# A change to a kernel

A Trainium2 kernel in Tile. Each change is traced through the code before it is run; then its result is given, and at the end why.

## The inputs

From the reference program:

~~~python
D_MODEL = 1024
BATCH = 1
SEQ = 1024
DEPTH = 2
GRID_W = 64
CTX_LEN = 256
HEAD_DIM = 64
N_Q_HEADS = 8
N_KV_HEADS = 2
Q_PER_KV = N_Q_HEADS // N_KV_HEADS
ATTN_WIDTH = N_Q_HEADS * HEAD_DIM
KV_WIDTH = N_KV_HEADS * HEAD_DIM
N_FOURIER_GROUPS = 8
FOURIER_GROUP_DIM = 64
FOURIER_WIDTH = N_FOURIER_GROUPS * FOURIER_GROUP_DIM
MIX_WIDTH = ATTN_WIDTH + FOURIER_WIDTH
IN_WIDTH = ATTN_WIDTH + 2 * KV_WIDTH + FOURIER_WIDTH
WINDOW = 128
BLOCK = 128
FFN_HIDDEN = -(-8 * D_MODEL // (3 * 256)) * 256
ROPE_THETA = 10000.0
ROPE_PAIRS_PER_AXIS = HEAD_DIM // 4
RMS_EPS = 1e-6
N_MOD = 6
NEG_INF = -1e30
kernel_name = 'hybrid_fourier_windowed_gqa_dit_block'
_drawn_inputs = setup_inputs
def setup_inputs(seed: int = 0) -> dict:
    key = jax.random.key(seed)
    ks = jax.random.split(key, 17)
    f32 = jnp.float32
    D = D_MODEL
    def nrm(k, shape, s):
        return jax.random.normal(k, shape, f32) * s
    return {
        'x': nrm(ks[0], (BATCH, SEQ, D), 1.0),
        'c': nrm(ks[1], (BATCH, D), 1.0),
        'ctx': nrm(ks[2], (BATCH, CTX_LEN, D), 1.0),
        'c_ctx': nrm(ks[3], (D,), 1.0),
        'w_ada': nrm(ks[4], (DEPTH, D, N_MOD * D), 0.5 * D ** -0.5),
        'b_ada': nrm(ks[5], (DEPTH, N_MOD * D), 0.02),
        'norm_pre_mix': 1.0 + nrm(ks[6], (DEPTH, D), 0.05),
        'norm_post_mix': 1.0 + nrm(ks[7], (DEPTH, D), 0.05),
        'norm_pre_ffn': 1.0 + nrm(ks[8], (DEPTH, D), 0.05),
        'norm_post_ffn': 1.0 + nrm(ks[9], (DEPTH, D), 0.05),
        'w_in': nrm(ks[10], (DEPTH, D, IN_WIDTH), D ** -0.5),
        'w_out': nrm(ks[11], (DEPTH, MIX_WIDTH, D), MIX_WIDTH ** -0.5),
        'w_fourier': nrm(ks[12], (DEPTH, N_FOURIER_GROUPS, FOURIER_GROUP_DIM, FOURIER_GROUP_DIM), FOURIER_GROUP_DIM ** -0.5),
        'sink': nrm(ks[13], (DEPTH, N_Q_HEADS), 0.5),
        'w_gate': nrm(ks[14], (DEPTH, D, FFN_HIDDEN), D ** -0.5),
        'w_up': nrm(ks[15], (DEPTH, D, FFN_HIDDEN), D ** -0.5),
        'w_down': nrm(ks[16], (DEPTH, FFN_HIDDEN, D), FFN_HIDDEN ** -0.5),
    }
def setup_inputs(seed=0):
    import zlib
    import numpy as np
    out = dict(_drawn_inputs(seed))
    spreads = {}
    factors = {'norm_pre_mix': 2.73, 'norm_post_mix': 2.752, 'norm_post_ffn': 2.807, 'sink': 64.0}
    for name, (base, spread) in spreads.items():
        noise = np.random.default_rng([zlib.crc32(name.encode()), seed]).standard_normal(out[name].shape)
        drawn = base * np.exp(spread * noise) if base else spread * noise
        out[name] = __import__('jax').numpy.asarray(drawn.astype(out[name].dtype))
    for name, factor in factors.items():
        out[name] = (out[name] * factor).astype(out[name].dtype)
    return out
~~~

## The kernel

This version passes the check below. Parts that the changes do not touch are left out, as marked.

~~~python
from itertools import chain
import numpy as np
import concourse.bacc as bacc
import concourse.bass as bass
import concourse.tile as tile
from concourse import mybir
from concourse.bass_utils import run_bass_kernel_spmd
F32 = mybir.dt.float32
F32R = mybir.dt.float32r
BF16 = mybir.dt.bfloat16
F16 = mybir.dt.float16
I32 = mybir.dt.int32
# ... lines 13 to 15 left out
L = 2
P = 128
D = 1024
KD = D // P
S = 1024
C = 256
T = C + S
BW = 640
HD = 64
NB = S // P
# ... lines 26 to 36 stand in the diff
def constants():
    f32 = np.float32
    c = np.zeros((P, NCONST), f32)
    c[:, ID0:ID0 + P] = np.eye(P, dtype=f32)
    c[:, ON0:ON0 + P] = 1.0
# ... lines 42 to 55 left out
    row = (pos // 64).astype(f32)
# ... lines 57 to 79 left out
def layout(inputs):
# ... lines 81 to 88 left out
    o["wada"] = w.transpose(0, 3, 1, 5, 6, 4, 2).reshape(L, 3, 2, KD, P, 1024)
    o["cvec"] = np.stack([a["c"][0], a["c_ctx"]]).reshape(2, 2, 4, P).transpose(1, 0, 2, 3).reshape(16, P)
    b = a["b_ada"].reshape(L, 3, 2, KD, P)
    o["bada"] = b.transpose(4, 0, 1, 3, 2).reshape(P, L, 48)
    g = np.stack([a[n] for n in ("norm_pre_mix", "norm_post_mix", "norm_pre_ffn", "norm_post_ffn")], axis=1)
    o["gain"] = g.reshape(L, 4, KD, P).transpose(3, 0, 1, 2)
    w = a["w_in"].reshape(L, KD, P, 10, P)
    w = w[:, :, :, [4, 5, 0, 1, 2, 3, 6, 7, 8, 9], :]
# ... lines 97 to 104 stand in the diff
        s = slice(HD * b, HD * b + HD)
        w[:, s, :, s] = f[:, :, b].transpose(0, 2, 1, 3)
    o["wfour"] = w
    o["sink"] = np.broadcast_to(a["sink"][None], (P, L, 8))
    return o
def mix(*parts):
    live = [[g, 0, n] for g, n in parts]
    while live:
        p = min(live, key=lambda e: e[1] / e[2])
        c = next(p[0], StopIteration)
        if c is StopIteration:
            live.remove(p)
        else:
            p[1] += 1 if c is None else c
def run(*gens):
    for g in gens:
        for _ in g:
            pass
def steps(gen, n):
    for _ in range(n):
        next(gen, None)
def part(gen, n):
    for _ in range(n):
        if next(gen, StopIteration) is StopIteration:
            return
        yield
# ... lines 131 to 133 left out
def cost(m, k, w):
    return m * k * 3 * w / 2400
# ... lines 136 to 143 left out
        for blk in range(1 if ctx else (C + P * self.k1 - 1) // BW + 1):
# ... lines 145 to 152 left out
        s = net.sc.tile([P, 1024], F32, tag="sc", name="score")
# ... lines 154 to 169 left out
        hs = slice(h, h + 1)
# ... lines 171 to 173 left out
        with net.tc.high_priority(offset=AHEAD_OF):
# ... lines 175 to 178 left out
        tp = net.ps.tile([P, 512], F32, tag="ps", name="tp")
# ... lines 180 to 184 left out
        parts = 1 if net.whole else 2
        pt = [net.PT[(net.npt + e) % len(net.PT)][:, 0:256 * n] for e in range(parts)]
        net.npt += parts
        with net.tc.high_priority(offset=AHEAD_OF):
# ... lines 189 to 198 left out
            self.pv = net.ps.tile([P, 384], F32, tag="ps", name="pv")
# ... lines 200 to 220 left out
class Net:
    def __init__(self, tc, pools, io):
        self.tc, self.nc, self.io = tc, tc.nc, io
        nc = self.nc
        (one, self.raw, self.w, self.tmp, self.rp, self.qsp, self.sm, self.sc, self.ps, *self.ar) = pools
        self.X = one.tile([P, KD, T], F32, name="X")
        self.arena = [None, None]
        self.new_arena(0)
        self.A = one.tile([P, 8 * BW + 4], F32, name="A")
# ... lines 230 to 239 left out
        self.Y = self.A[:, 0:8 * BW].rearrange("p (k n) -> p k n", k=KD)
        self.cst = one.tile([P, NCONST - 2 * P], F32, name="cst")
        self.bf = one.tile([P, 3 * P], BF16, name="bf")
        self.half = one.tile([P, KD, 2, 2], F32, name="half")
# ... lines 244 to 246 left out
        self.gain = one.tile([P, L, 4, KD], F32, name="gain")
        self.bf1 = one.tile([P, P], BF16, name="bf1")
        self.sink = one.tile([P, L, 8], BF16, name="sink")
        self.mhalf = one.tile([P, 8], F32, name="mhalf")
        self.mod = [one.tile([P, 3, KD, 2, 2], F32, name=f"mod{l}") for l in range(L)]
        self.scl = [one.tile([P, 4, KD, 2], F32, name=f"scl{l}") for l in range(L)]
        self.fsc = [one.tile([P, 2, KD, 2], F32, name=f"fsc{l}") for l in range(L)]
        self.fpow = [one.tile([P, 2, 1], I32, name=f"fpow{l}") for l in range(L)]
# ... lines 255 to 270 stand in the diff
        nc.sync.dma_start(self.bada[:], io["bada"])
        sink = self.tmp.tile([P, L, 8], F32, tag="t", name="sink0")
        nc.sync.dma_start(sink[:], io["sink"])
        msk = self.tmp.tile([P, 2 * P], F32, tag="t", name="msk")
        nc.sync.dma_start(msk[:], io["const"][:, ML0:NCONST])
        self.ident = self.cst[:, ID0:ID0 + P]
# ... lines 277 to 287 left out
        for i in range(3):
            row = slice(32 * i, 32 * i + 1)
            nc.vector.tensor_copy(self.sink[row], sink[row])
            if i < 2:
                nxt = slice(32 * i + 32, 32 * i + 33)
                part = self.tmp.tile([P, L, 8], BF16, tag="t", name="part")
# ... lines 294 to 309 left out
    def halves(self, i, shape, types, name):
        return [self.ar[i].tile(shape, t, tag=f"half{n}", name=f"{name}{n}") for n, t in enumerate(types)]
    def new_arena(self, i, second=F32R):
        self.arena[i] = self.halves(i, [P, 8 * BW], (F32R, second), f"arena{i}")
        return self.arena[i]
    def both(self, arena, c0=0, c1=BW):
        at = lambda k, i: BW * (2 * (k % 4) + i)
# ... lines 317 to 330 left out
            t = self.ps.tile([P, 512], F32, tag="ps", name="accn")
            yield a, a + h, t[:, 0:h], [(t[:, 0:h], 0, h)]
    def psum(self, w):
        t = self.sc.tile([P, 1024], F32, tag="sc", name="acc")
        if w > 512:
            h = w // 2
            return t[:, 512 - h:512 + h], [(t[:, 512 - h:512], 0, h), (t[:, 512:512 + h], h, w)]
        return t[:, 0:w], [(t[:, 0:w], 0, w)]
    def weight(self, src, w=1024):
        nc = self.nc
        raw = self.raw.tile([P, 1024], F32, tag="raw", name="raw")
        self.loaded = nc.sync.dma_start(raw[:, 0:w], src)
        hi = self.w.tile([P, 1024], F32R, tag="w", name="hi")
        lo = self.w.tile([P, 1024], F32R, tag="w", name="lo")
# ... lines 345 to 348 left out
        nc, one, n = self.nc, float(1 << 23), bits.shape[1]
# ... lines 350 to 357 left out
        ps = self.ps.tile([P, 2 * NP], F32, tag="ps", name="wsum")[:, 0:b - a]
# ... lines 359 to 362 left out
    def norms(self, l):
        for i in range(2 * AHEAD):
            self.start(l, i)
            yield
        self.factor(l, 0, 2 * AHEAD)
# ... lines 368 to 370 left out
    def load(self, l, i):
        raw = [self.raw.tile([P, 1024], F32, tag="raw", name="raw") for _ in range(2)]
        for j in range(2):
            self.loaded = self.nc.sync.dma_start(raw[j][:], self.io[("wgate", "wup")[i % 2]][l, i // 2 + NP * j])
        return raw
    def start(self, l, i):
        raw = self.load(l, i)
# ... lines 378 to 382 left out
    def copy(self, l, i, j, n):
        return self.wc[l, i // 2, i % 2, j].rearrange("p (e n) -> p e n", e=2)[:, :, 0:n]
    def sums(self, l, i, raw, out, keep):
        nc = self.nc
        s = self.sp[l][:, 0, i:i + 1].bitcast(F32)
        made = []
# ... lines 389 to 393 left out
        def parts(j, src):
            hi, lo = out(j)
            nc.scalar.activation(hi, src, AF.Copy, scale=s)
            nc.vector.scalar_tensor_tensor(lo, src, s, hi, op0=ALU.mult, op1=ALU.subtract)
            if keep:
                nc.scalar.dma_start(self.copy(l, i, j, self.WIDE[j])[:, 0], hi)
                made.append((j, lo))
        q = slice(0, 512), slice(512, 1024)
        a11, a12, a21, a22 = raw[0][:, q[0]], raw[0][:, q[1]], raw[1][:, q[0]], raw[1][:, q[1]]
        parts(0, raw[0][:])
# ... lines 404 to 413 stand in the diff
        parts(3, raw[1][:])
        yield
        store()
    def ahead(self, l):
        def out(j):
            t = self.w.tile([P, 2, 1024], F16, tag="w", name="wa")
            return [t[:, e, 0:self.WIDE[j]] for e in range(2)]
        for i in range(2 * AHEAD):
            yield from self.sums(l, i, self.load(l, i), out, True)
    def wino(self, l, i, raw=None):
        tiles = [self.w.tile([P, 2048], F16, tag="w", name="ww") for _ in range(4)]
# ... lines 425 to 448 left out
    def ada(self, l, units, ahead, spare, rest=0.5):
        nc = self.nc
        todo = [(u, q) for u in units for q in range(4)]
        raws, spare = [], list(spare)
        def load():
            if todo:
                u, q = todo.pop(0)
                if spare:
                    raw = spare.pop(0)
                else:
                    raw = self.raw.tile([P, 1024], F32, tag="raw", name="wada")[:].rearrange("p (k n) -> p k n", k=2)
                self.loaded = nc.sync.dma_start(raw, self.io["wada0"][u, q].rearrange("p (k n) -> p k n", k=2))
                raws.append(raw)
        def finish(u, t):
            p2 = self.ps.tile([P, 8], F32, tag="ps", name="ada2")
# ... lines 464 to 478 left out
            ps = self.ps.tile([P, 512], F32, tag="ps", name="ada")
# ... lines 480 to 514 left out
        ps = self.ps.tile([P, P], F32, tag="ps", name="fps")
        nc.tensor.matmul(ps[0:1, :], col, self.ident, start=True, stop=True)
        nc.vector.tensor_reduce(m[0:1, :], ps[0:1, :], axis=AX.X, op=ALU.max)
        ps = self.ps.tile([P, 8], F32, tag="ps", name="fps")
# ... lines 519 to 523 left out
        scl, sh = self.scl[l][:, 2, :, 0:nj], self.mod[l][:, 1, :, 1, 0:nj]
# ... lines 525 to 529 left out
        ps = self.highest(m[:, 2:3])
# ... lines 531 to 533 left out
        for i, src in enumerate((scl, sh)):
            nc.vector.tensor_scalar(self.fsc[l][:, i, :, 0:nj], src, a, None, op0=ALU.mult)
    def modulation(self, l, parts):
        nc, part = self.nc, self.half
# ... lines 538 to 557 left out
    def stats(self, src, w, key):
        nc = self.nc
        s = self.rp.tile([P, BW], F32, tag="r", name="ssq")
        for k in range(KD):
            if k == 0:
                nc.scalar.activation(s[:, 0:w], src(k), AF.Square)
            else:
                t = self.tmp.tile([P, BW], F32, tag="t", name="sq")
                nc.scalar.activation(t[:, 0:w], src(k), AF.Square)
                nc.vector.tensor_tensor(s[:, 0:w], s[:, 0:w], t[:, 0:w], op=ALU.add)
            if k % 2:
                yield
        n = w // P
        ps = self.ps.tile([P, 8], F32, tag="ps", name="nps")
        for t in range(n):
            nc.tensor.matmul(ps[:, t:t + 1], s[:, P * t:P * t + P], self.ones[:, 0:1], start=True, stop=True)
        m = self.sm.tile([P, 8], F32, tag="nm", name="nm")
        r = self.sm.tile([P, 8], F32, tag="nr", name="nr")
        e = self.sm.tile([P, 8], F32, tag="ne", name="ne")
        m, r, e = m[:, 0:n], r[:, 0:n], e[:, 0:n]
        with self.tc.high_priority(offset=1000):
            nc.vector.tensor_scalar(m, ps[:, 0:n], 1.0 / D, EPS, op0=ALU.mult, op1=ALU.add)
            nc.gpsimd.tensor_tensor(r, m, self.mhalf[:, 0:n], op=ALU.pow)
            nc.vector.tensor_tensor(e, r, r, op=ALU.mult)
            nc.vector.tensor_tensor(e, e, m, op=ALU.mult)
            nc.vector.tensor_scalar(e, e, -0.5, 1.5, op0=ALU.mult, op1=ALU.add)
            nc.vector.tensor_tensor(r, r, e, op=ALU.mult)
        self.rs[key] = r
        yield
# ... lines 587 to 607 stand in the diff
        for s0, s1, j in self.segs(a, b):
            c = slice(s0 - a, s1 - a)
            self.nc.vector.scalar_tensor_tensor(out[:, c], src[:, c], scl[:, k, j:j + 1], r[:, c],
                                                op0=ALU.mult, op1=ALU.mult)
    def shifted(self, l, a, b, k, t, arena):
        hh, hl = self.both(arena)(k)
        for s0, s1, j in self.segs(a, b):
            c = slice(s0 - a, s1 - a)
            sh = self.mod[l][:, 0, k, 0, j:j + 1]
# ... lines 617 to 625 stand in the diff
        scl, sh = self.fsc[l][:, 0], self.fsc[l][:, 1]
        r = self.spread(key, w)
        yield
        def parts(k, c, src):
            n = src.shape[1] // h
            src = src.rearrange("p (c n) -> p c n", c=n)
            hi, lo = (G[k // 2][:, k % 2, e, c:c + n, 0:h] for e in range(2))
            nc.scalar.copy(hi, src)
            nc.vector.tensor_tensor(lo, src, hi, op=ALU.subtract)
        for k in range(KD // 2):
# ... lines 636 to 643 left out
            one, two = u
# ... lines 645 to 647 left out
            nc.vector.tensor_tensor(one[:, 0:h], one[:, h:w], one[:, 0:h], op=ALU.subtract)
            nc.vector.tensor_tensor(one[:, h:w], two[:, h:w], one[:, h:w], op=ALU.subtract)
            parts(k, 3, one)
            nc.vector.tensor_tensor(two[:, h:w], two[:, h:w], one[:, 0:h], op=ALU.subtract)
            nc.vector.tensor_tensor(two[:, 0:h], two[:, 0:h], two[:, h:w], op=ALU.subtract)
            parts(k, 5, two)
            yield
    def postnorm(self, l, which, a, b, done=None, share=False, y=None):
# ... lines 656 to 675 stand in the diff
        for mt in order:
            a = C if (l == 1 and blk == 0 and mt >= 2) else b0
            w = b1 - a
            wt = self.weight(self.io["win"][l, mt])
            for r0, r1, ps, parts in self.regions(w, narrow and mt != 1):
                yield from self.gemm([(parts, wt)], self.both(self.H, a - b0 + r0), KD)
                self.evac(mt, ps, a + r0, a + r1)
            self.ready.add((l, blk, mt))
# ... lines 684 to 690 left out
    def evac(self, mt, ps, a, b):
        nc = self.nc
        w = b - a
        if mt == 0:
            kr = self.tmp.tile([P, BW], F32, tag="t", name="kr")
            self.rope(kr, ps, a, b)
            for g in range(2):
                sl = slice(HD * g, HD * g + HD)
                hi, lo = self.KHI[g], self.KLO[g]
# ... lines 700 to 709 left out
                p2 = self.ps.tile([P, 512], F32, tag="ps", name="vps")
# ... lines 711 to 738 left out
        blk = q0 // BW
# ... lines 740 to 781 left out
        self.nc.vector.tensor_tensor(lo, src, hi.bitcast(F32), op=ALU.subtract)
    def fourier(self, l):
        nc, X, H = self.nc, self.X, self.both(self.H, 0, 512)
        assert all((l, b, m) in self.ready for b in range(2) for m in range(6, 10))
# ... lines 786 to 808 left out
        now = fold(0)
        for i, c0 in ((0, CC0), (1, SS0)):
            ps = self.ps.tile([P, 512], F32, tag="ps", name="abps")
# ... lines 812 to 819 left out
                ps = self.ps.tile([P, 512], F32, tag="ps", name="v12")
# ... lines 821 to 825 left out
        wp = self.ps.tile([P, 8], F32, tag="ps", name="wps")
# ... lines 827 to 832 left out
                ps = self.ps.tile([P, 512], F32, tag="ps", name="pq")
# ... lines 834 to 866 left out
            ps = self.ps.tile([P, 512], F32, tag="ps", name="vc")
# ... lines 868 to 878 left out
            po = self.ps.tile([P, C], F32, tag="ps", name="fc")
# ... lines 880 to 889 left out
    def outproj(self, l, a, b, narrow=False):
# ... lines 891 to 894 left out
        for k in range(KD):
            self.split(*self.both(self.H, 0, w)(k), self.X[:, k, a:b])
        yield 0.1
        for m in range(KD):
            wt = self.weight(self.io["wout"][l, m])
# ... lines 900 to 909 stand in the diff
        def begin():
            if fresh:
                i = fresh.pop(0)
                raws[i] = self.start(l, i)
        def ready(m):
            i = 2 * m[1] + m[2]
            if m[1] >= AHEAD and i not in both:
# ... lines 917 to 919 left out
        def matrix(blk, f, kind):
# ... lines 921 to 924 left out
            g, to = self.GT[j], self.GT[2 * kind + j]
            one = self.ps.tile([P, 512], F32, tag="ps", name="p1")[:, 0:h]
            rest = self.sc.tile([P, 1024], F32, tag="sc", name="p2")
            two, three = rest[:, 0:h], rest[:, 512:512 + h]
            def product(ps, a, c, start):
                w, o = ops[a]
                for k in range(KD // 2):
                    for t, (e, x) in enumerate(((0, 0), (1, 0), (0, 1))):
                        at = 1024 * e + o + P * k
                        nc.tensor.matmul(ps, w[:, at:at + P], G[k // 2][:, k % 2, x, c, 0:h], start=(start and k + t == 0),
                                         stop=(k == KD // 2 - 1 and t == 2), skip_group_check=True)
            C21, C22, C11, C12 = (to[:, q, 0:h] for q in range(4))
# ... lines 937 to 953 left out
            if kind == 0:
                nc.scalar.activation(to[:, 1:4, 0:h], to[:, 1:4, 0:h], AF.Silu, scale=inv)
            else:
                nc.vector.scalar_tensor_tensor(to[:, 1:4, 0:h], to[:, 1:4, 0:h], inv, g[:, 1:4, 0:h],
                                               op0=ALU.mult, op1=ALU.mult)
            yield
            product(one, 3, 5, False)
            if kind == 0:
                nc.scalar.activation(C21, one, AF.Silu, scale=inv)
# ... lines 963 to 968 stand in the diff
            e = self.he[:, blk, f:f + 1]
# ... lines 970 to 988 stand in the diff
        for m, after in zip(seq + [None], seq[1:] + [None, None]):
            if m == (1, AHEAD - 1, 0):
                begin()
            now = matrix(*m) if m else iter(())
            for n, who in enumerate((now, now, before, now, before, now, now)):
                if who is not None and next(who, 0) is None:
# ... lines 995 to 1010 stand in the diff
        self.nc.vector.tensor_reduce(self.dmax[:], ss[:], axis=AX.X, op=ALU.max)
    def down_scale(self, blk):
# ... lines 1013 to 1019 stand in the diff
            nc.vector.scalar_tensor_tensor(m[:, 1:2], m[:, 0:1], m[:, 0:1], self.dmax[:], op0=ALU.mult, op1=ALU.mult)
            nc.vector.tensor_scalar(sq[:], m[:, 1:2], 1e-30, None, op0=ALU.max)
            ps = self.ps.tile([P, 8], F32, tag="ps", name="dsum")[:, 0:1]
# ... lines 1023 to 1076 stand in the diff
    def program(self):
        nc = self.nc
        A, B = (0, BW), (BW, T)
        for k in range(KD):
            nc.sync.dma_start(self.X[:, k, 0:BW], self.io["xin"][:, k, 0:BW])
        spare = [self.X[:, 2 * i:2 * i + 2, BW:BW + 512] for i in range(4)]
        spare += [self.A[:, 1024 * i:1024 * i + 1024].rearrange("p (k n) -> p k n", k=2) for i in range(5)]
        early = self.ada(0, range(4), (4, 12), spare)
        next(early)
# ... lines 1086 to 1092 stand in the diff
        for u in range(4):
            steps(early, 6)
            steps(pre, 2)
            steps(ops, 2)
        with self.tc.issue_after(self.loaded.ins):
            self.rope_tables()
            for k in range(KD):
                nc.sync.dma_start(self.X[:, k, BW:T], self.io["xin"][:, k, BW:T])
        work = self.ada(0, range(4, 12), (), [], 1.7)
        first, side = iter(()), self.xstats(*B, "B")
        for l in range(L):
            last = l == L - 1
            self.turn_to(l)
            if l == 0:
                steps(side, 4)
                run(self.inproj0(tiles, weights, out))
# ... lines 1109 to 1115 stand in the diff
                mix((self.inproj(l, 0, (1, 0, 2, 3, 4, 5)), cost(6, KD, BW - C)), (side, 8))
            blocks = [A, B] if l == 0 else [(C, C + 512), (C + 512, T)]
            w = blocks[0][1] - blocks[0][0]
            queries = [(False, n) for n in range(NB)]
            if l == 0:
                queries = [(True, 0), (True, 1)] + queries
            fill = chain(self.inproj(l, 0, (6, 7, 8, 9) if l == 0 else (9,)), self.operands(l, *B),
                         self.inproj(l, 1, range(10), True), self.fourier(l), self.outproj(l, *blocks[0], True))
            early = chain(self.norms(l), self.ahead(l)) if l == 0 else iter(())
            mix((fill, FILL[l]), (self.attn(l, queries), ATT[l]), (work, 20), (early, 8 * AHEAD))
# ... lines 1126 to 1138 stand in the diff
                         self.prenorm(l, *blocks[0], "A", self.G[0]))
            mix((self.outproj(l, *blocks[1]), cost(KD, KD, w)), (side, 29))
            self.G[1] = operands(l % 2)
            side = chain(self.postnorm(l, 0, *blocks[1], spill), self.xstats(*blocks[1], "B"),
                         self.prenorm(l, *blocks[1], "B", self.G[1]))
            mod = lambda *parts: iter(()) if last else self.modulation(l + 1, parts)
            one = 84 * w / 4800
# ... lines 1146 to 1177 stand in the diff
    arrays = {**layout(inputs), **constants()}
    arrays = {n: np.ascontiguousarray(arrays[n]) for n in INS}
    nc = bacc.Bacc("TRN2", target_bir_lowering=False, num_devices=1, dynamic_dma_scratch_size=1024)
    io = {n: nc.dram_tensor("in_" + n, a.shape, mybir.dt.from_np(a.dtype), kind="ExternalInput").ap()
          for n, a in arrays.items()}
    io["out"] = nc.dram_tensor("out", (P, KD, S), F32, kind="ExternalOutput").ap()
# ... lines 1184 to 1189 left out
def build(tc, io):
    psum = bass.MemoryType.PSUM
    with (tc.tile_pool(name="one", bufs=1) as one, tc.tile_pool(name="raw", bufs=4) as raw,
          tc.tile_pool(name="w", bufs=8) as w, tc.tile_pool(name="ar0", bufs=1) as ar0,
          tc.tile_pool(name="ar1", bufs=1) as ar1, tc.tile_pool(name="tmp", bufs=5) as tmp, tc.tile_pool(name="rp", bufs=2) as rp,
          tc.tile_pool(name="qsp", bufs=2) as qsp, tc.tile_pool(name="sm", bufs=4) as sm,
          tc.tile_pool(name="sc", bufs=2, space=psum) as sc, tc.tile_pool(name="ps", bufs=4, space=psum) as ps):
        net = Net(tc, (one, raw, w, tmp, rp, qsp, sm, sc, ps, ar0, ar1), io)
        net.program()
~~~

## The check

Each version is built for the chip and then run in the instruction-level simulator with its race detector on. The run must end, and the outputs must be finite and agree with the reference within bounds. A version can fail by a data race, a semaphore race, a deadlock, NaN or inf, wrong values, a read of memory that it has not written, or a refusal by the build. The simulator fills memory that was never written with NaN and refuses most reads of bytes that still belong to an earlier tile. Tile gives a tile its slot at its first write; tiles of one tag take their slots in the order in which the code first writes them, while other ready work may be reordered; a deadlock over slots is found when the kernel is built. The race detector takes semaphore waits and drains, with what follows from them, as order. Queue order serves between TensorE's matmuls and transposes, except in the row-tile case below; on another engine it does not order a compute instruction's write after an earlier compute instruction's read, whatever the distance. It also counts as data races, when nothing orders them, two engines on one PSUM bank and 32-partition quadrant, reads included; two matmuls from different row tiles of one tiling mode into one bank and quadrant; and two Pool instructions in which different Q7 cores both read or both write the same 16 partitions, the cores being counted from each operand's start partition. A wait on an engine's compute instruction covers its earlier compute instructions. Most reads of SBUF or PSUM bytes last written under another tensor's name are refused, padding included.

## Change 1, to the kernel above

~~~diff
--- before.py
+++ after.py
@@ -26,11 +26,14 @@
 HID = 2816
 KH_ = HID // P
 NP = KH_ // 2
-PAIRS = [(0, 4), (4, 8), (8, 11)]
+DUOS = [(f, min(f + 2, NP)) for f in range(0, NP, 2)]
 HB = BW // 2
 AHEAD_OF = 400
 AHEAD = 4
-KEPT = 8
+KEPT = (0, 1, 4, 5)
+ORDERS = [(0, 1, 4, 5, 2, 3, 6, 7, 8, 9, 10), tuple(range(NP))]
+LOOK = 3
+SEVEN = [(1, 3, 0), (5, 2, 0), (2, 0, 0), (4, 1, 1), (3, 1, 0), (6, 0, 1), (0, 2, 1)]
 EPS = 1e-6
 NEG = -1e30
 ID0, ON0, CC0, SS0, SEL0, ML0, MR0, NCONST = 0, 128, 256, 384, 512, 514, 642, 770
@@ -97,8 +100,8 @@
     o["win"] = w.transpose(0, 3, 2, 1, 4).reshape(L, 10, P, 1024)
     for n, m in (("w_out", KD), ("w_gate", KH_), ("w_up", KH_)):
         o[n.replace("_", "")] = a[n].reshape(L, KD, P, m, P).transpose(0, 3, 2, 1, 4).reshape(L, m, P, 1024)
-    w = a["w_down"].reshape(L, 2, NP, P, KD, P)[:, ::-1]
-    o["wdown"] = w.transpose(0, 4, 3, 2, 1, 5).reshape(L, KD, P, HID)
+    w = a["w_down"].reshape(L, 2, NP, P, 2, KD // 2, P)[:, :, :, :, ::-1]
+    o["wdown"] = w.transpose(0, 5, 3, 2, 4, 1, 6).reshape(L, KD // 2, P, 512 * NP)
     w = np.zeros((L, P, 4, P), np.float32)
     f = a["w_fourier"].reshape(L, 4, 2, HD, HD)
     for b in range(2):
@@ -255,16 +258,17 @@
         self.sp = [one.tile([P, 2, 2 * NP], I32, name=f"sp{l}") for l in range(L)]
         self.pe = one.tile([P, 2 * NP], I32, name="pe")
         self.ss = one.tile([P, 2, 2 * NP], F32, name="ss")
-        self.dss = one.tile([P, KD * len(PAIRS)], F32, name="dss")
+        self.dss = one.tile([P, KD // 2 * len(DUOS)], F32, name="dss")
         self.dmax = one.tile([P, 1], F32, name="dmax")
         self.he = one.tile([P, 2, NP], I32, name="he")
         self.dn = [one.tile([P, NP], F32, name=f"dn{i}") for i in range(2)]
         self.dback = [one.tile([P, 2, 1], I32, name=f"dback{i}") for i in range(2)]
+        self.dneg = [one.tile([P, 1], F32, name=f"dneg{i}") for i in range(2)]
         self.inv = [one.tile([P, 2 * NP], F32, name=f"inv{l}") for l in range(L)]
         self.cs = tc.dram_tile([2, 2, 512], F32, name="cs")
         self.xs = tc.dram_tile([P, KD, T], F32, name="xs")
         self.wc = tc.dram_tile([L, AHEAD, 2, 4, P, 2048], F16, name="wc")
-        self.hs = tc.dram_tile([2, NP, 2, P, 2 * BW], F16, name="hs")
+        self.hs = tc.dram_tile([2, NP, P, 14 * HB], F16, name="hs")
         nc.sync.dma_start(cin[:], io["cin"])
         nc.sync.dma_start(self.cst[:], io["const"][:, 0:ML0])
         nc.sync.dma_start(self.gain[:], io["gain"])
@@ -404,10 +408,11 @@
         parts(1, a22)
         yield
         store()
-        nc.vector.tensor_tensor(a22, a21, a22, op=ALU.add)
-        nc.vector.tensor_tensor(a21, a11, a21, op=ALU.subtract)
-        nc.vector.tensor_tensor(a11, a22, a11, op=ALU.subtract)
-        nc.vector.tensor_tensor(a12, a12, a11, op=ALU.subtract)
+        eng = nc.vector if keep else nc.gpsimd
+        eng.tensor_tensor(a22, a21, a22, op=ALU.add)
+        eng.tensor_tensor(a21, a11, a21, op=ALU.subtract)
+        eng.tensor_tensor(a11, a22, a11, op=ALU.subtract)
+        eng.tensor_tensor(a12, a12, a11, op=ALU.subtract)
         parts(2, raw[0][:])
         yield
         store()
@@ -587,21 +592,24 @@
     def spread(self, key, w):
         nc = self.nc
         r = self.rs.pop(key)
-        ps = self.sc.tile([P, 1024], F32, tag="sc", name="rps")
-        for t in range(w // P):
-            nc.tensor.transpose(ps[:, P * t:P * t + P], r[:, t:t + 1].broadcast_to([P, P]), self.ident)
         rr = self.rp.tile([P, BW], F32, tag="r", name="r")
-        nc.scalar.copy(rr[:, 0:w], ps[:, 0:w])
+        for a in range(0, w, 384):
+            b = min(w, a + 384)
+            ps = self.ps.tile([P, 512], F32, tag="ps", name="rps")
+            for t in range(a // P, b // P):
+                nc.tensor.transpose(ps[:, P * t - a:P * t + P - a], r[:, t:t + 1].broadcast_to([P, P]), self.ident)
+            nc.scalar.copy(rr[:, a:b], ps[:, 0:b - a])
         return rr
     def xstats(self, a, b, key):
         return self.stats(lambda k: self.X[:, k, a:b], b - a, key)
-    def scaled(self, l, which, a, b, key):
+    def scaled(self, l, a, b, key, x=None):
+        x = x or (lambda k: self.X[:, k, a:b])
         yield
         yield
         r = self.spread(key, b - a)
         yield
         for k in range(KD):
-            self.scale(self.scl[l][:, 0], a, b, r, k, self.X[:, k, a:b])
+            self.scale(self.scl[l][:, 0], a, b, r, k, x(k), x(k))
             yield
     def scale(self, scl, a, b, r, k, out, src=None):
         src = self.X[:, k, a:b] if src is None else src
@@ -617,9 +625,9 @@
             self.nc.scalar.activation(hh[:, c], t[:, c], AF.Identity, bias=sh)
             self.nc.vector.scalar_tensor_tensor(hl[:, c], t[:, c], sh, hh[:, c].bitcast(F32),
                                                 op0=ALU.add, op1=ALU.subtract)
-    def operands(self, l, a, b):
+    def operands(self, l, a, b, x=None):
         for k in range(KD):
-            self.shifted(l, a, b, k, self.X[:, k, a:b], self.arena[l % 2])
+            self.shifted(l, a, b, k, x(k) if x else self.X[:, k, a:b], self.arena[l % 2])
             yield 0.1
     def prenorm(self, l, a, b, key, G):
         nc, w, h = self.nc, b - a, (b - a) // 2
@@ -656,20 +664,19 @@
         nc = self.nc
         w = b - a
         src = self.io["xin"] if l == 0 and which == 0 else self.xs
-        x = lambda k: self.X[:, k, a:b]
-        y = y or x
-        yield from self.stats(y, w, "post")
+        x = y or (lambda k: self.X[:, k, a:b])
+        yield from self.stats(x, w, ("post", a))
         yield
         yield
-        r = self.spread("post", w)
+        r = self.spread(("post", a), w)
         for k in range(KD):
             res = self.tmp.tile([P, BW], F32, tag="t", name="res")[:, 0:w]
             nc.sync.dma_start(res, src[:, k, a:b])
-            self.scale(self.scl[l][:, 1 + 2 * which], a, b, r, k, x(k), y(k))
+            self.scale(self.scl[l][:, 1 + 2 * which], a, b, r, k, x(k), x(k))
             eng = nc.gpsimd if share and k % 2 == 0 else nc.vector
             eng.tensor_tensor(x(k), res, x(k), op=ALU.add)
             if done:
-                done(k, a, b)
+                done(k, a, b, x(k))
             yield
     def inproj(self, l, blk, order, narrow=False):
         b0, b1 = BW * blk, BW * blk + BW
@@ -900,10 +907,18 @@
             for r0, r1, ps, parts in self.regions(w, narrow):
                 yield from self.gemm([(parts, wt)], self.both(self.H, r0), KD)
                 nc.scalar.copy(self.X[:, m, a + r0:a + r1], ps)
+    def cells(self, flat, h):
+        return [v.rearrange("p (e n c) -> p e n c", e=2, c=h) for v in flat]
+    def beside(self, half, i, h):
+        at = 14 * h * i
+        return self.cells([half[:, at + 4 * h * j:at + min(4 * h * j + 4 * h, 14 * h)] for j in range(4)], h)
+    def within(self, i, a, b):
+        row = lambda k: self.X[:, k, a:b].bitcast(F16)
+        w = b - a
+        return self.cells([row(4 * i), row(4 * i + 1), row(4 * i + 2), row(3)[:, w * i:w * i + w]], w // 2)
     def keep(self, f, blocks):
-        a, b = blocks[f // 4]
-        return [self.X[:, 2 * (f % 4) + e, a:b].bitcast(F16) for e in range(2)]
-    def ffn_up(self, l, blocks, seq):
+        return self.within(f % 4, *blocks[f // 4])
+    def ffn_up(self, l, blocks, seq, hooks):
         nc, h = self.nc, (blocks[0][1] - blocks[0][0]) // 2
         fresh = [2 * f + k for f in range(AHEAD, NP) for k in range(2)]
         raws, both = {}, {}
@@ -963,6 +978,12 @@
                 yield
                 return
             nc.vector.scalar_tensor_tensor(C21, one, inv, g[:, 0, 0:h], op0=ALU.mult, op1=ALU.mult)
+            t13, t24 = (self.tmp.tile([P, 2, HB], F32, tag="t", name="hsum") for _ in range(2))
+            T1, T3, T2, T4 = (t[:, i, 0:h] for t in (t13, t24) for i in range(2))
+            nc.gpsimd.tensor_tensor(T1, C11, C12, op=ALU.subtract)
+            nc.gpsimd.tensor_tensor(T3, C22, C12, op=ALU.add)
+            nc.gpsimd.tensor_tensor(T2, C22, T1, op=ALU.subtract)
+            nc.gpsimd.tensor_tensor(T4, T2, C21, op=ALU.subtract)
             src = to[:, :, 0:h]
             mx = self.sm.tile([P, 1], F32, tag="mx", name="hm")
             sp = self.sm.tile([P, 1], I32, tag="sp", name="hp")
@@ -970,19 +991,20 @@
             nc.vector.tensor_reduce(mx[:], src, axis=AX.XY, op=ALU.max, apply_absolute_value=True)
             nc.vector.tensor_scalar(mx[:], mx[:], 1e-30, None, op0=ALU.max)
             nc.vector.tensor_scalar(e, mx[:].bitcast(I32), 23, None, op0=ALU.logical_shift_right)
-            nc.vector.tensor_scalar(sp[:], e, -float(1 << 23), 268.0 * (1 << 23), op0=ALU.mult, op1=ALU.add)
+            nc.vector.tensor_scalar(sp[:], e, -float(1 << 23), 266.0 * (1 << 23), op0=ALU.mult, op1=ALU.add)
             s = sp[:].bitcast(F32)
-            kept = blk == 0 and f < KEPT
-            if kept:
-                hi, lo = self.keep(f, blocks)
-            else:
-                hi, lo = (self.tmp.tile([P, 4 * HB], F16, tag="t", name="hid")[:, 0:4 * h] for _ in range(2))
-            hv, lv = (v.rearrange("p (q n) -> p q n", q=4) for v in (hi, lo))
-            nc.scalar.activation(hv, src, AF.Copy, scale=s)
-            nc.vector.scalar_tensor_tensor(lv, src, s, hv, op0=ALU.mult, op1=ALU.subtract)
-            if not kept:
-                for part, v in enumerate((hi, lo)):
-                    nc.sync.dma_start(self.hs[blk, f, part, :, 0:4 * h], v)
+            kept = self.keep(f, blocks) if blk == 0 and f in KEPT else None
+            for j, v in ((0, to[:, 0:2, 0:h]), (3, to[:, 2:3, 0:h]), (1, t13[:, :, 0:h]), (2, t24[:, :, 0:h])):
+                if kept:
+                    hi, lo = (kept[j][:, e] for e in range(2))
+                else:
+                    n = (2 if j == 3 else 4) * h
+                    t = self.tmp.tile([P, 4 * HB], F16, tag="t", name="hid")[:, 0:n]
+                    hi, lo = (t.rearrange("p (e n c) -> p e n c", e=2, c=h)[:, e] for e in range(2))
+                nc.scalar.activation(hi, v, AF.Copy, scale=s)
+                nc.vector.scalar_tensor_tensor(lo, v, s, hi, op0=ALU.mult, op1=ALU.subtract)
+                if not kept:
+                    nc.sync.dma_start(self.hs[blk, f, :, 4 * h * j:4 * h * j + n], t)
             yield
         c = 12 * h / 2400
         before = None
@@ -995,16 +1017,16 @@
                     yield c
                 if n == 4 and after:
                     ready(after)
-                if n == 1 and m == (1, NP - 1, 1):
-                    self.down_scale(0)
+                if (m, n) in hooks:
+                    hooks[m, n]()
             before = now
     def down_norms(self, l):
         ss = self.dss
         n = 0
-        for m in range(KD):
-            for p0, p1 in PAIRS:
-                raw = self.raw.tile([P, 1024], F32, tag="raw", name="raw")[:, 0:2 * P * (p1 - p0)]
-                self.nc.sync.dma_start(raw, self.io["wdown"][l, m, :, 2 * P * p0:2 * P * p1])
+        for m in range(KD // 2):
+            for f0, f1 in DUOS:
+                raw = self.raw.tile([P, 1024], F32, tag="raw", name="raw")[:, 0:512 * (f1 - f0)]
+                self.nc.sync.dma_start(raw, self.io["wdown"][l, m, :, 512 * f0:512 * f1])
                 self.nc.scalar.activation(raw, raw, AF.Square, accum_out=ss[:, n:n + 1])
                 n += 1
                 yield 1
@@ -1013,7 +1035,7 @@
         nc, r = self.nc, self.dn[blk]
         one = float(1 << 23)
         with self.tc.high_priority(offset=1000):
-            nc.vector.tensor_scalar(r[:].bitcast(I32), self.he[:, blk], one, -14 * one, op0=ALU.mult, op1=ALU.add)
+            nc.vector.tensor_scalar(r[:].bitcast(I32), self.he[:, blk], one, -12 * one, op0=ALU.mult, op1=ALU.add)
             m = self.sm.tile([P, 2], F32, tag="fm", name="dm")
             sq = self.sm.tile([P, 1], BF16, tag="sq", name="dq")
             nc.vector.tensor_reduce(m[:, 0:1], r[:], axis=AX.X, op=ALU.max)
@@ -1023,54 +1045,105 @@
             nc.tensor.matmul(ps, self.bf1[:], sq[:], start=True, stop=True)
             self.power(self.dback[blk], ps.bitcast(I32), 24, 204)
             nc.vector.tensor_scalar(r[:], r[:], self.dback[blk][:, 0].bitcast(F32), None, op0=ALU.mult)
+            nc.vector.tensor_scalar(self.dneg[blk][:], self.dback[blk][:, 1].bitcast(F32), -1.0, None, op0=ALU.mult)
+    def fetch(self, blk, f):
+        at = 0
+        for v in self.places[blk][f]:
+            n = 2 * v.shape[2] * v.shape[3]
+            self.nc.sync.dma_start(v.rearrange("p e n c -> p (e n c)"), self.hs[blk, f, :, at:at + n])
+            at += n
     def hidden(self, l, blocks):
-        w2 = 2 * (blocks[0][1] - blocks[0][0])
-        near, far = (self.halves(i, [P, 4, 2, 2 * BW], (F16, F16), "hid") for i in (1 - l % 2, l % 2))
-        n = NP - KEPT
-        places = [[self.keep(f, blocks) for f in range(KEPT)] + [[near[i // 4][:, i % 4, e, 0:w2] for e in range(2)] for i in range(n)],
-                  [[near[(n + i) // 4][:, (n + i) % 4, e, 0:w2] for e in range(2)] for i in range(n)]
-                  + [[far[i // 4][:, i % 4, e, 0:w2] for e in range(2)] for i in range(KEPT)]]
-        def read(blk, f):
-            for e in range(2):
-                self.nc.sync.dma_start(places[blk][f][e], self.hs[blk, f, e, :, 0:w2])
-        def rest():
-            for f in range(NP):
-                read(1, f)
-                yield
-        for f in range(KEPT, NP):
-            read(0, f)
-        return places, rest()
-    def ffn_down(self, l, blk, places, c0, c1, dst):
-        nc, w = self.nc, c1 - c0
-        back = self.dback[blk][:, 1].bitcast(F32)
+        (a0, b0), _ = blocks
+        h = (b0 - a0) // 2
+        self.near = self.halves(1 - l % 2, [P, 32 * HB], (F16, F16), "hid")
+        self.places = [{f: self.keep(f, blocks) for f in KEPT}, {f: self.within(f - 2, a0, b0) for f in (2, 3)}]
+        for i, (f, g) in enumerate(((2, 4), (3, 5), (6, 6), (7, 7))):
+            self.places[0][f] = self.places[1][g] = self.beside(self.near[i // 2], i % 2, h)
+    def hidden_far(self, l, h):
+        far = self.halves(l % 2, [P, 32 * HB], (F16, F16), "hid")
+        p, q = self.places
+        for i, f in enumerate((8, 9, 10)):
+            p[f] = q[f] = self.beside(far[i // 2], i % 2, h)
+        q[0] = self.beside(far[1], 1, h)
+        ends = [t[:, 28 * h:32 * h] for t in (*self.near, *far)]
+        q[1] = self.cells([*ends[:3], ends[3][:, 0:2 * h]], h)
+    def down_weights(self, l, blk, m, f, raw):
+        nc = self.nc
+        q = lambda i, j: raw[:, P * i:P * j]
+        r = self.dn[blk][:, f:f + 1]
+        nc.gpsimd.tensor_tensor(q(4, 6).rearrange("p (i c) -> p i c", i=2), q(1, 3).rearrange("p (i c) -> p i c", i=2),
+                                q(0, 1).unsqueeze(1).broadcast_to([P, 2, P]), op=ALU.subtract)
+        nc.gpsimd.tensor_tensor(q(6, 7), q(4, 5), q(2, 3), op=ALU.add)
+        nc.gpsimd.tensor_tensor(q(7, 8), q(3, 4), q(6, 7), op=ALU.subtract)
+        t = self.w.tile([P, 2, 1024], F16, tag="w", name="wd")
+        hi, lo = (t[:, e, 0:7 * P] for e in range(2))
+        nc.scalar.activation(hi, q(1, 8), AF.Copy, scale=r)
+        nc.vector.scalar_tensor_tensor(lo, q(1, 8), r, hi, op0=ALU.mult, op1=ALU.subtract)
+        return t
+    def ffn_down(self, l, blk, w, dst, free=None):
+        nc, h = self.nc, w // 2
+        back, neg = self.dback[blk][:, 1].bitcast(F32), self.dneg[blk][:]
+        todo = [(m, f) for m in range(KD // 2) for f in ORDERS[blk]]
+        raws, made = [], []
+        def load():
+            if todo:
+                m, f = todo.pop(0)
+                raw = self.raw.tile([P, 1024], F32, tag="raw", name="raw")
+                nc.sync.dma_start(raw[:, 0:512], self.io["wdown"][l, m, :, 512 * f:512 * f + 512])
+                raws.append((m, f, raw))
+        def make():
+            if raws:
+                made.append(self.down_weights(l, blk, *raws.pop(0)))
+                load()
+        for _ in range(LOOK):
+            load()
+        yield 0
+        for _ in range(LOOK):
+            make()
+        yield 0
+        if self.acc is None:
+            self.acc = [self.ps.tile([P, 512], F32, tag="ps", name="dacc") for _ in range(3)]
+            two = [self.sc.tile([P, 1024], F32, tag="sc", name="dacc") for _ in range(2)]
+            self.acc += [t[:, 512 * i:512 * i + 512] for t in two for i in range(2)]
+        acc = [a[:, 0:h] for a in self.acc]
+        stt = lambda out, i, by, add: nc.vector.scalar_tensor_tensor(out, acc[i], by, add, op0=ALU.mult, op1=ALU.add)
         t = 0
-        for m in range(KD):
-            ps, parts = self.psum(w)
-            for p0, p1 in PAIRS:
-                n = 2 * P * (p1 - p0)
-                raw = self.raw.tile([P, 1024], F32, tag="raw", name="raw")
-                nc.sync.dma_start(raw[:, 0:n], self.io["wdown"][l, m, :, 2 * P * p0:2 * P * p1])
-                wt = self.w.tile([P, 2, 1024], F16, tag="w", name="wd")
-                for f in range(p0, p1):
-                    c = slice(2 * P * (f - p0), 2 * P * (f - p0) + 2 * P)
-                    r = self.dn[blk][:, f:f + 1]
-                    nc.scalar.activation(wt[:, 0, c], raw[:, c], AF.Copy, scale=r)
-                    nc.vector.scalar_tensor_tensor(wt[:, 1, c], raw[:, c], r, wt[:, 0, c], op0=ALU.mult, op1=ALU.subtract)
-                for f in range(p0, p1):
-                    xs = [v.rearrange("p (s n) -> p s n", s=2)[:, :, c0:c1] for v in places[blk][f]]
-                    for s in range(2):
-                        k = slice(2 * P * (f - p0) + P * s, 2 * P * (f - p0) + P * s + P)
-                        for i, (e, x) in enumerate(((0, 0), (1, 0), (0, 1))):
-                            for out, u, v in parts:
-                                nc.tensor.matmul(out, wt[:, e, k], xs[x][:, s, u:v], start=(f + s + i == 0),
-                                                 stop=(f == NP - 1 and s == 1 and i == 2))
-                                t += (v - u) / 2400
+        for m in range(KD // 2):
+            C11, C12, C21, C22 = (dst(m + 4 * i)[:, h * j:h * j + h] for i in range(2) for j in range(2))
+            order = ORDERS[blk]
+            for group in [order[i:i + 1] for i in range(NP - 3)] + [order[NP - 3:]]:
+                while raws and len(made) < len(group) + LOOK:
+                    make()
+                now = [(f, made.pop(0)) for f in group]
+                for i, (a, j, c) in enumerate(SEVEN):
+                    for f, wt in now:
+                        for n, (e, x) in enumerate(((0, 0), (1, 0), (0, 1))):
+                            nc.tensor.matmul(acc[i], wt[:, e, P * a:P * a + P], self.places[blk][f][j][:, x, c],
+                                             start=(f == order[0] and n == 0), stop=(f == order[-1] and n == 2))
+                            t += h / 2400
+                    if len(group) > 1:
+                        with self.tc.high_priority(offset=100):
+                            if i == 0:
+                                nc.scalar.activation(C11, acc[0], AF.Copy, scale=back)
+                            elif i == 1:
+                                stt(C12, 1, back, C11)
+                            elif i == 2:
+                                stt(C11, 2, back, C11)
+                            elif i == 3:
+                                stt(C21, 3, neg, C12)
+                            elif i == 4:
+                                stt(C22, 4, back, C21)
+                                stt(C12, 4, back, C12)
+                            elif i == 5:
+                                stt(C12, 5, back, C12)
+                            else:
+                                stt(C21, 6, neg, C21)
                     if t > GRAIN:
                         yield t
                         t = 0
-            nc.scalar.activation(dst(m), ps, AF.Copy, scale=back)
-            yield t
-            t = 0
+                if free and m == KD // 2 - 1:
+                    for f in group:
+                        free(f)
     def rope_tables(self):
         self.nc.sync.dma_start(self.COS, self.io["rope"][:, 0])
         self.nc.sync.dma_start(self.SIN, self.io["rope"][:, 1])
@@ -1086,7 +1159,7 @@
         tiles = (1, 0, 2)
         weights = [self.weight(self.io["win"][0, mt]) for mt in tiles]
         run(self.xstats(*A, "A"))
-        pre = self.scaled(0, 0, *A, "A")
+        pre = self.scaled(0, *A, "A")
         ops = self.operands(0, *A)
         next(early), steps(pre, 3)
         out = [list(self.regions(BW, i == 2)) for i in range(3)]
@@ -1109,7 +1182,7 @@
             else:
                 mix((self.inproj(l, 0, (6, 7, 8)), cost(3, KD, BW - C)), (first, 9))
                 self.rope_tables()
-            side = chain(side, self.scaled(l, 0, *B, "B"))
+            side = chain(side, self.scaled(l, *B, "B"))
             if l == 0:
                 mix((self.inproj(l, 0, (3, 4, 5)), cost(3, KD, BW)), (side, 10))
             else:
@@ -1126,13 +1199,10 @@
             def operands(i):
                 return [t[:].rearrange("p (k e c n) -> p k e c n", k=2, e=2, c=7)
                         for t in self.halves(i, [P, 2 * 2 * 7 * HB], (F16, F16), "ffn")]
-            def spill(k, a, b):
-                nc.sync.dma_start(self.xs[:, k, a:b], self.X[:, k, a:b])
-            def done(k, a, b, last=last):
-                if last:
-                    nc.sync.dma_start(self.io["out"][:, k, a - C:b - C], self.X[:, k, a:b])
-                else:
-                    nc.sync.dma_start(self.xs[:, k, a:b], self.X[:, k, a:b])
+            def spill(k, a, b, v):
+                nc.sync.dma_start(self.xs[:, k, a:b], v)
+            def done(k, a, b, v, last=last):
+                nc.sync.dma_start(self.io["out"][:, k, a - C:b - C] if last else self.xs[:, k, a:b], v)
             self.G = [operands(1 - l % 2), None]
             self.ffn_scale(l)
             side = chain(self.postnorm(l, 0, *blocks[0], spill, share=True), self.xstats(*blocks[0], "A"),
@@ -1146,32 +1216,49 @@
             seq = [(blk, f, kind) for blk in range(2) for f in range(AHEAD) for kind in range(2)]
             seq += [(blk, f, kind) for f in range(AHEAD, NP - 1) for kind in range(2) for blk in range(2)]
             seq += [(blk, NP - 1, kind) for blk in range(2) for kind in range(2)]
-            up = self.ffn_up(l, blocks, seq)
+            self.acc = None
+            first = lambda m: self.Y[:, m, 0:w]
+            (a0, b0), (a1, b1) = blocks
+            follow = {1: (2, 3), 3: (4, 5), 7: (6, 7), 10: (8, 9, 10)}
+            def free(f):
+                for g in follow.get(f, ()):
+                    self.fetch(1, g)
+            down = [self.ffn_down(l, 0, w, first, free),
+                    self.ffn_down(l, 1, w, lambda m: self.X[:, m, a1:b1])]
+            def early():
+                next(down[0])
+                self.hidden(l, blocks)
+                for f in (2, 3, 6, 7):
+                    self.fetch(0, f)
+            up = self.ffn_up(l, blocks, seq, {((1, NP - 1, 0), 5): early, ((1, NP - 1, 1), 1): lambda: self.down_scale(0),
+                                              ((1, NP - 1, 1), 5): lambda: next(down[0])})
             mix((part(up, 14 * AHEAD - 2), 2 * AHEAD * one), (side, 46))
             mix((part(up, 14 * AHEAD - 7), 2 * AHEAD * one), (self.down_norms(l), 24))
-            mix((up, one * (44 - 4 * AHEAD)), (mod(0, 1), 64), (iter(()) if last else self.norms(l + 1), 2 * AHEAD))
-            places, rest = self.hidden(l, blocks)
-            down = lambda blk, c0, c1, dst: (self.ffn_down(l, blk, places, c0, c1, dst), cost(KD, KH_, c1 - c0))
-            first = lambda m: self.Y[:, m, 0:w]
-            (a0, b0), (a1, b1) = blocks
+            mix((up, one * (44 - 4 * AHEAD)), (mod(0, 1, 2), 96), (iter(()) if last else self.norms(l + 1), 2 * AHEAD))
+            self.hidden_far(l, w // 2)
+            for f in (8, 9, 10):
+                self.fetch(0, f)
+            def rest():
+                for f in range(2):
+                    self.fetch(1, f)
+                    yield
             norm = self.postnorm(l, 1, a0, b0, done, y=first)
+            c = 42 * NP * w / 2400
             if not last:
-                pre, side = self.ahead(l + 1), mod(2)
-                mix(down(0, 0, w, first), (part(pre, 4 * AHEAD), 4 * AHEAD), (side, 32), (rest, 14))
+                pre = self.ahead(l + 1)
+                mix((down[0], c), (part(pre, 4 * AHEAD), 4 * AHEAD), (rest(), 4))
                 self.down_scale(1)
-                side = chain(norm, self.xstats(*A, "A"), self.scaled(l + 1, 0, *A, "A"))
-                mix(down(1, 0, w, lambda m: self.X[:, m, a1:b1]), (side, 32), (pre, 8 * AHEAD))
+                side = chain(norm, self.stats(first, w, "A"), self.scaled(l + 1, *A, "A", first))
+                mix((down[1], c), (side, 32), (pre, 4 * AHEAD))
                 self.new_arena((l + 1) % 2)
-                run(self.operands(l + 1, *A))
+                run(self.operands(l + 1, *A, first))
                 first, side = self.postnorm(l, 1, a1, b1, done), self.xstats(*B, "B")
             else:
-                mix(down(0, 0, w, first), (rest, 14))
+                mix((down[0], c), (rest(), 4))
                 self.down_scale(1)
-                h = w // 2
-                m = a1 + h
-                mix(down(1, 0, h, lambda k: self.X[:, k, a1:m]), (norm, 13))
-                mix(down(1, h, w, lambda k: self.X[:, k, m:b1]), (self.postnorm(l, 1, a1, m, done), 14))
-                run(self.postnorm(l, 1, m, b1, done, share=True))
+                mix((down[1], c), (norm, 16))
+                m = a1 + w // 2
+                mix((self.postnorm(l, 1, a1, m, done, share=True), 14), (self.postnorm(l, 1, m, b1, done, share=True), 14))
 INS = ["xin", "cin", "cvec", "wada0", "wada", "bada", "gain", "win", "wout", "wgate", "wup", "wdown", "wfour", "sink",
        "const", "rope", "tabs", "alt"]
 def kernel(**inputs):
~~~

### Trace

1. The hunks, in order.
- Constants: `DUOS` (6 ranges), `KEPT = (0, 1, 4, 5)`, `ORDERS`, `LOOK = 3`, `SEVEN`.
- `wdown` becomes `(L, 4, P, 5632)`, four 128-column quarters per `f`.
- `dss` has 24 columns; `dneg` is new; `hs` becomes `[2, NP, P, 14*HB]`.
- `sums`: four adds move to GpSimd when `keep` is false.
- `spread` moves from tag `sc` to tag `ps`, in pieces of 384 columns; `scaled` takes a source `x`.
- `operands` and `postnorm` take a source; `done` receives the view.
- `cells`, `beside`, `within`, `keep`: F16 views in `X` and the arenas; `ffn_up` takes `hooks`.
- `T1..T4` on GpSimd into two tag `t` tiles; exponent 268 to 266; four hi/lo stores; hooks are called.
- `down_norms`: 4 x 6 loads. `down_scale`: -14 to -12, writes `dneg`.
- `fetch`, `hidden`, `hidden_far`, `down_weights`, and a new `ffn_down`: 7 accumulators (3 `ps` tiles, 2 `sc` tiles), prefetch on tags `raw` and `w`.
- `program`: new signatures, hooks, `mod(0, 1, 2)`, new mixes.

2. Space. `hsum` is 2 x 320 x 4 = 2560 B and `hid` 1280 x 2 = 2560 B, both equal to `[P, BW]` F32. The arena halves are 32 x 320 x 2 = 20480 B = 8 x 640 x 4. Growth is a few bytes of `dneg`.

3. Algebra. The quarters are q0 = a21, q1 = a22, q2 = a11, q3 = a12. The `wd` blocks 0..6 are a22, a11, a12, a22-a21, a11-a21, a22-a21+a11, and a12 minus block 5. With b11 = `C11` and so on, `SEVEN` gives P0 = a11·b11, P1 = block5·T2, P2 = a12·b21, P3 = block4·T3, P4 = block3·T1, P5 = block6·b22, P6 = a22·T4.
- C11 = P0+P2.
- C12 = P0+P1+P4+P5: the a11 terms give b12, a12 gives b22, and (a22-a21)(T2+T1-b22) = 0.
- C21 = P0+P1-P3-P6 = a21·b11 + a22·b21.
- C22 = P0+P1-P3+P4 = a21·b12 + a22·b22.
The `stt` chain builds exactly these four.

4. Scaling. `s` has exponent field 266-e and `r` has e-12; the sum 254 makes the product 1. Scaled values stay below 2^13, and T4 sums four of them, below 2^15, which fits F16.

5. Places. `within(i)` uses rows 4i..4i+2 and half i of row 3: 4h+4h+4h+2h = 14h, the width of an `hs` row. Block 1's `fetch` of f = 2, 3 into block 0 of `X` follows `free(1)` in the last `m`, after f = 0, 1 have been read there. `first` is `Y`, and `postnorm`, `stats`, `scaled` and `operands` all follow it to `Y`. `q[1]` uses the tails 28h..32h, which `beside` (2 x 14h) leaves alone. Every place of block 1 is fetched: 0, 1 by `rest`, the others by `follow`.

6. PSUM. Each `acc[i]` has a bank to itself, with `start` at `order[0]`, n = 0. The Trainium skill, page "PSUM — Partial Sum Buffer", states that the first matmul of a group clears the written-bits over its whole bank; no two groups share one here. Can holding 3 of 4 `ps` slots and both `sc` slots through both `down` passes block the side work? `dsum`, `nps` and `rps` are each read and released before the next is written, and `spread` no longer takes `sc`. One slot serves.

7. GpSimd operands. `down_weights`, `T1..T4` and `sums` touch only SBUF tiles starting at partition 0, so core k keeps to its own 16 partitions throughout. No PSUM operand reaches that engine.

8. How many `raw` slots does `ffn_down` hold? The pool has `bufs=4`. `for _ in range(LOOK): load()` loads three. `make` does `raws.pop(0)` and then `load()`, so `raws` holds three at every yield until `todo` (44 entries) empties. A held tile's last readers are `nc.scalar.activation(hi, q(1, 8), ...)` and the `scalar_tensor_tensor` after it; the activation is the first write of a `wd` tile of tag `w`. A held `raw` slot is thus freed only after a later `wd` has been first written.

9. At the hooks. The mix gives `norms` 8 steps, the last `start` near progress 7/8. `up` has about 308-54-49 = 205 steps left, 29.3 `one` against the weight 28, an estimate that errs by running past 1; `early` fires in the second-last matrix, after that `start`. The body of `modulation` is left out, so its use of `raw` is not judged. The three `wd` made at (1, 10, 1), n = 5 come after `before` has finished with the four `ww` tiles of kind 0, so tag `w` has room.

10. Layer 0: `mix((down[0], c), (part(pre, 16), 16), (rest(), 4))`. All start at 0, so `down[0]` runs first: `make` brings `made` to 4, matmuls run, and it yields with three loaded, unconsumed `raw` tiles (f = 2, 3, 6 of m = 0 if the yield falls in the first group; `GRAIN` is left out, and the count is three in any case). `pre` runs next: `self.sums(l, i, self.load(l, i), out, True)`. `load` writes two `raw` tiles, A = `raw[0]` and B = `raw[1]`. A takes the fourth slot and B needs a fifth.

11. Can a slot come free for B? In `sums`, `parts(0, raw[0][:])` is line 403 and `parts(1, a22)` line 404, with the `yield` only after both. `out(j)` makes a fresh tag `w` tile each time: wa0 from A, then wa1 from `a22 = raw[1][:, q[1]]`, which is B. The next `make` comes later in the code, so its `wd` is first written after wa1.
- B waits for a `raw` slot.
- The three `ffn_down` slots wait for their `wd` writes.
- Those `wd` writes wait in tag order for wa1.
- wa1 waits for B.
- A is held until `parts(2, raw[0][:])`, which follows `a22 = a21 + a22`, a read of B.
Reordering of other ready work does not help: the GpSimd sums in `down_weights` can run, but they do not release `raw`. The removed `ffn_down` loaded one `raw` and wrote its `wd` before the first yield, so no slot was held across a step of `pre`. The cycle is closed on every schedule.

12. Remaining places. Tag `w` peaks at 3 + `LOOK` = 6 `wd` tiles plus two `wa`, which is 8 of 8 and not over. The second mix, `(down[1], c), (side, 32), (pre, 16)`, repeats the clash of step 11. In the last mix the keys `("post", a)` differ, 768 and 1024, and w = 256 gives one `rps` piece.

13. Weighing. Shapes, space, values and PSUM use close in steps 2 to 7. The slot cycle between tags `raw` and `w` in step 11 is certain from the printed lines and is met when the kernel is built, before any simulated access could race or read stale bytes. The forecast is a deadlock over slots at the first `ahead(1)` step beside `down[0]`.

Verdict before the run: it deadlocks (chance of passing: 10 in 100).

### Result

The version deadlocked.

~~~text
DeadlockException: Deadlock detected!
Tile raw_11869 (needed by I-11871, InstDMACopy from kernel.py::378) is waiting for a slot of tag 'raw' (without tag= or offset=, a tile's tag is its name) of pool 'raw' (bufs=4); all of that tag's slots are held by raw_11756, raw_11764, raw_11860, raw_11868.
If the tiles on a line above must be live at the same time, raise bufs= for their tag or give some of them another tag.
  line 1271, in kernel: with tile.TileContext(nc, schedule_with_timeline_sim=True) as tc:
~~~

## Trying a fix

Steps 10 and 11 found it: `raw_11868` and `raw_11869` fit A and B of one `load`, and `raw_11756`, `raw_11764`, `raw_11860` fit the three tiles that `LOOK = 3` keeps in `raws`. Only two slots may stay held there. Lowering `LOOK` keeps the prefetch and covers both `down` passes.

~~~diff
--- before.py
+++ after.py
@@ -33,5 +33,5 @@
 KEPT = (0, 1, 4, 5)
 ORDERS = [(0, 1, 4, 5, 2, 3, 6, 7, 8, 9, 10), tuple(range(NP))]
-LOOK = 3
+LOOK = 2
 SEVEN = [(1, 3, 0), (5, 2, 0), (2, 0, 0), (4, 1, 1), (3, 1, 0), (6, 0, 1), (0, 2, 1)]
 EPS = 1e-6
~~~

Two prefetched tiles plus A and B make 4 of 4 `raw` slots. `make` emits the last reads of its tile before `load` writes the next one. If `part(pre, 16)` stops with A and B held, the two loads of `down[1]` still fit. Tag `w` peaks at five `wd` plus two `wa`, 7 of 8. The remaining risk is a fault in the F16 scaling or the new places, or in the left-out lines, that the deadlock hid. Chance of passing: 77 in 100.

The patched version passed the check.

The pass confirms that two held `raw` tiles leave both slots for `load`, in both `down` mixes; the patched version was not run on a chip. It is a cure. It gives up one `wdown` tile loaded ahead and, as `LOOK` also bounds `made`, one `wd` tile made ahead; the rest of the change stands. The 7 of 8 for tag `w` rests partly on left-out lines and was not measured.

## Why change 1 failed

The deciding rule is the builder's: tiles of one tag are first written in the order of the code, so a held tile whose release needs a later first write on another tag cannot give way while an earlier first write on that tag itself waits for the held slot. `load` stands in the passing kernel too; there `ffn_down` wrote each `wd` before it yielded, so none of its own `raw` tiles crossed a yield unconsumed.

On a chip. The build stops while the instructions are being ordered, so no program exists and nothing reaches a chip.

On a chip. The build stops while the instructions are being ordered, so no program exists and nothing reaches a chip.

The trace in hindsight. The forecast was right. Steps 8, 10 and 11 decided it. Step 12 is right that the second mix repeats the clash: `mix` adds 0 at each `yield 0` and picks the first of equals, so `down[1]` loads before `pre` steps again. Step 9 rested on left-out `modulation` and an estimated step count, steps 10 and 12 on left-out `GRAIN` and `sums` lines. The patched version's pass bears out steps 2 to 7 in the simulator. It settles the `modulation` doubt only with two tiles held, and leaves step 12's count of 8 for tag `w` untested, since `LOOK` is lower.

To carry over. When a change adds a prefetch that leaves loaded tiles unconsumed across a yield, add those held slots to what the interleaved generators hold at once on that tag and compare with `bufs`. If the sum is larger, check whether the release of a held slot waits, by the write order of a tag or by data, for a tile that itself needs a held slot; such a cycle deadlocks.
